# A change to a kernel

A Trainium2 kernel in raw Bass. Each change is traced through the code before it is run; then its result is given, and at the end why.

## The inputs

From the reference program:

~~~python
D_MODEL = 1024
BATCH = 1
SEQ = 512
DEPTH = 1
HG_WIDTH = D_MODEL // 2
HG_HEAD_DIM = 128
HG_HEADS = HG_WIDTH // HG_HEAD_DIM
ML_WIDTH = D_MODEL - HG_WIDTH
ML_V_DIM = 128
ML_HEADS = ML_WIDTH // ML_V_DIM
ML_QK_DIM = ML_V_DIM // 2
D_MIX = HG_WIDTH + ML_WIDTH
CONV_WIDTH = 4
D_FF = 2816
CHUNK = 64
EPS = 1e-6
SPLIT_SIZES = (HG_WIDTH, HG_WIDTH, HG_WIDTH, HG_WIDTH,
               ML_HEADS * ML_QK_DIM, ML_HEADS * ML_QK_DIM,
               ML_WIDTH, ML_WIDTH,
               ML_HEADS, ML_HEADS)
D_IN = 4 * HG_WIDTH + 2 * ML_HEADS * ML_QK_DIM + 2 * ML_WIDTH + 2 * ML_HEADS
PLE_DIM = 256
FFN_RES_WEIGHT = 0.5
NORM_EPS = 1e-6
Q_BLOCK = 128
MLA_HEADS = 8
MLA_NOPE = 64
MLA_ROPE = 32
MLA_QK = MLA_NOPE + MLA_ROPE
MLA_V = 64
Q_LORA = 384
KV_LORA = 256
ROPE_BASE = 10000.0
SB_HEADS = 8
SB_HEAD_DIM = 64
SB_WIDTH = SB_HEADS * SB_HEAD_DIM
MLA_WIDTH = MLA_HEADS * MLA_V
COL_CQ = Q_LORA
COL_CKV = KV_LORA
COL_KROPE = MLA_ROPE
COL_SB = 3 * SB_WIDTH
def setup_inputs(seed=0):
    out = dict(first_inputs(seed))
    for name, value in second_inputs(seed + 1).items():
        if name != "x":
            out[name + "_2"] = value
    return out
def setup_inputs(seed=0):
    import zlib
    import numpy as np
    out = dict(_drawn_inputs(seed))
    spreads = {}
    factors = {'conv_b': 4.801,
     'ffn1_norm_2': 8.0,
     'mix_norm_2': 8.0,
     'q_latent_norm_2': 8.0,
     'kv_latent_norm_2': 8.0,
     'q_head_norm_2': 8.0,
     'k_head_norm_2': 8.0,
     'ffn2_norm_2': 23.198,
     'ple_norm_2': 64.0,
     'p_2': 2.772,
     'w_ple_gate_2': 4.148,
     'w_ple_proj_2': 2.77}
    for name, (base, spread) in spreads.items():
        noise = np.random.default_rng([zlib.crc32(name.encode()), seed]).standard_normal(out[name].shape)
        drawn = base * np.exp(spread * noise) if base else spread * noise
        out[name] = __import__('jax').numpy.asarray(drawn.astype(out[name].dtype))
    for name, factor in factors.items():
        out[name] = (out[name] * factor).astype(out[name].dtype)
    return out
~~~

## The kernel

This version passes the check below. Parts that the changes do not touch are left out, as marked.

~~~python
import numpy as np
import concourse.bass as bass
from concourse import mybir
from concourse.alu_op_type import AluOpType as ALU
F32 = mybir.dt.float32
F32R = mybir.dt.float32r
I32 = mybir.dt.int32
U32 = mybir.dt.uint32
BF16 = mybir.dt.bfloat16
ACT = mybir.ActivationFunctionType
AX = mybir.AxisListType
P = 128
T = 512
NT = T // P
D = 1024
KD = D // P
# ... lines 17 to 19 left out
HEADS = 4
# ... lines 21 to 25 left out
AH = 8
NOPE, ROPE, QK, HV = 64, 32, 96, 64
KCQ, KCKV = 3, 2
# ... lines 29 to 32 left out
C_ID, C_ONE, C_LE, C_LT, C_NSUF, C_NONE, C_NGT, C_NGE, C_LEVEL = (i * P for i in range(9))
LEVELS = (1, 2, 4, 8, 16, 32)
# ... lines 35 to 46 left out
CAUSAL = [(i, i * P, P, i * P) for i in range(NT)] + [(0, P, 3 * P, T), (2, 3 * P, P, T + 3 * P), (1, 2 * P, 2 * P, 2 * T)]
N_CAUSAL = 2 * T + 2 * P
def causal_column(i, j):
    if i == j:
        return i * P
    return next(c + j * P - t0 for (n, t0, w, c) in CAUSAL[NT:] if n == i)
# ... lines 53 to 61 left out
CHUNKS = ([("ffn1_in", i) for i in range(2 * KF)] + [("ffn1_out", i) for i in range(KF)]
# ... lines 63 to 69 left out
NUMBER = {c: n for n, c in enumerate(CHUNKS)}
# ... lines 71 to 84 left out
OUT_FACTOR = (0.5, 1.0, 0.5, 0.5, 1.0, 0.5)
LATE = (0, 2, 3, 4, 5, 6)
class Box:
    def __init__(self, nc, a, out):
        self.nc, self.a, self.out = nc, a, out
        at = (nc.sbuf_base + 63) // 64 * 64
# ... lines 91 to 104 left out
        self.sc = [place(f"scratch{i}", T, F32, at + i * T * 4) for i in range(7)]
        at += 7 * T * 4
        self.scf = place("scratch_f32", 7 * T, F32, scratch_at)
# ... lines 108 to 118 left out
        self.big = place("work", 2 * KF * T, F32, at)
        self.psum = nc.alloc_psum_tensor("psum", [P, 8 * T], F32)
        self.ps = [self.psum[:, b * T:(b + 1) * T] for b in range(8)]
        self.y_ss, self.y_r, self.x_ss, self.x_r = (self.misc[:, NT * n:NT * (n + 1)] for n in range(4))
        self.half = self.misc[:, 16:16 + NT]
# ... lines 124 to 128 left out
        self.gains_loaded, self.p_loaded, self.stored = sem("gains_loaded"), sem("p_loaded"), sem("stored")
        self.w_landed = [sem(f"w_landed{s}") for s in range(RAW)]
        self.w_split, self.w_used = sem("w_split"), sem("w_used")
# ... lines 132 to 141 left out
        self.proj_scaled = sem("proj_scaled")
# ... lines 143 to 148 left out
        self.turned, self.turned_copied = sem("turned"), sem("turned_copied")
# ... lines 150 to 158 left out
        self.lat_sq, self.lat_summed, self.lat_scaled = sem("lat_sq"), sem("lat_summed"), sem("lat_scaled")
        self.lat_hi, self.lat_lo, self.gate_sig = sem("lat_hi"), sem("lat_lo"), sem("gate_sig")
        self.rope_gains_loaded, self.rope_ready = sem("rope_gains_loaded"), sem("rope_ready")
        self.kr_turned, self.kr_step = sem("kr_turned"), sem("kr_step")
        self.up_done, self.head_sq, self.head_summed = sem("up_done"), sem("head_sq"), sem("head_summed")
        self.head_root, self.head_inv, self.head_normed = sem("head_root"), sem("head_inv"), sem("head_normed")
        self.head_rot, self.head_roped = sem("head_rot"), sem("head_roped")
        self.head_turned, self.head_copied, self.v_copied = sem("head_turned"), sem("head_copied"), sem("v_copied")
        self.masks_done = sem("masks_done")
        self.z_logits, self.z_copied, self.z_act, self.soft_dve = sem("z_logits"), sem("z_copied"), sem("z_act"), sem("soft_dve")
        self.soft_hi, self.soft_lo, self.soft_summed = sem("soft_hi"), sem("soft_lo"), sem("soft_summed")
        self.z_added, self.z_weights, self.z_values, self.z_out = sem("z_added"), sem("z_weights"), sem("z_values"), sem("z_out")
        self.logits_done, self.row_max, self.neg_max = sem("logits_done"), sem("row_max"), sem("neg_max")
        self.probs_done, self.rs_inv, self.divided = sem("probs_done"), sem("rs_inv"), sem("divided")
        self.p_turned, self.p_copied, self.o_values, self.o_out = sem("p_turned"), sem("p_copied"), sem("o_values"), sem("o_out")
# ... lines 174 to 177 left out
    def cst(self, c, n=P, rows=slice(0, P)):
        return self.const[rows, c:c + n]
# ... lines 180 to 248 left out
    pool, H = k.nc.gpsimd, Heads(k)
# ... lines 250 to 386 left out
def pe_causal_values(pe, out, v, w):
    blocks = sorted(CAUSAL, key=lambda x: (x[0], x[1]))
    for n, (i, t0, width, c) in enumerate(blocks):
        m = pe.matmul(out[:, t0:t0 + width], v(i), w[:, c:c + width], start=n == 0, stop=n == len(blocks) - 1, skip_group_check=True)
    return m
def state(k, c, h):
    at = 8 * T + (c - 1) * HEADS * P if c <= 4 else 24 * T + (c - 5) * HEADS * P
# ... lines 394 to 400 left out
        self.S = k.scf[:, T:5 * T]
# ... lines 402 to 413 left out
def pe_gated_mixer(k):
# ... lines 415 to 472 left out
    def logits(h):
        rows = slice((h % 2) * ML_QK, (h % 2 + 1) * ML_QK)
        qh, kh = tile(g.mqk, h // 2)[rows, :], tile(g.mqk, 2 + h // 2)[rows, :]
        if h:
            pe.wait_ge(k.decayed, h)
            pe.wait_ge(k.weighed, h)
        else:
            pe.wait_ge(k.turned_copied, 9)
            pe.wait_ge(k.seq_dve, 7)
            pe.wait_ge(k.conv_silu, 1)
        pe.matmul(k.ps[3], k.const[0:HEADS, C_SEL + h * P:C_SEL + (h + 1) * P], g.M, start=True, stop=True).then_inc(k.m_spread, 1)
        for (i, t0, n, c) in ML_CAUSAL:
            m = pe.matmul(k.psum[:, c:c + n], kh[:, i * P:(i + 1) * P], qh[:, t0:t0 + n], start=True, stop=True)
        m.then_inc(k.qk_product, 1)
    def values(h):
        E, sum_w = g.E[h % 2], k.ps[7][:, 128:128 + HEADS * NT]
        pe.wait_ge(k.masked, h + 1)
        if h:
            pe.wait_ge(k.hd_copied, HEADS + h)
        else:
            pe.wait_ge(k.cols_done, 1)
        for n, (i, t0, width, c) in enumerate(sorted(ML_CAUSAL)):
            m = pe.matmul(k.ps[6][:, t0:t0 + width], g.mv[:, (h * NT + i) * P:(h * NT + i + 1) * P], E[:, c:c + width],
                          start=n == 0, stop=n == NT - 1, skip_group_check=True)
        m.then_inc(k.hd_out, 1)
        for j in range(NT):
            for i in range(j + 1):
                c = ML_BASE[i] + (j - i) * P
                m = pe.matmul(sum_w[:, h * NT + j:h * NT + j + 1], E[:, c:c + P], k.cst(C_ONE, 1), start=i == 0, stop=i == j)
        m.then_inc(k.den_done, 1)
# ... lines 503 to 598 left out
ROPE_ROWS = slice(NOPE, QK)
def pe_attention_mixer(k):
    pe = k.nc.tensor
    pe_enter(k, 4, "proj_in")
    for i in range(2, 34):
        if i >= 4:
            pe.wait_ge(k.proj_scaled, i - 3)
        pe_dense(k, "proj_in", i, CHUNK_BANK[i % 4])
        if i == 8:
            pe_latent_sums(k, 0, KCQ, 0)
        elif i == 11:
# ... lines 610 to 618 stand in the diff
    pe_merge(k)
def pe_latent_sums(k, first, count, bank):
    pe = k.nc.tensor
    for t in range(count):
        pe.wait_ge(k.lat_sq, first + t + 1)
        pe.matmul(k.ps[bank], k.cst(C_ONE), k.sc[1 + t % 2][:, :], start=t == 0, stop=t == count - 1).then_inc(k.lat_summed, 1)
def pe_turn_key_rope(k):
    pe = k.nc.tensor
    pe.wait_ge(k.proj_scaled, KCQ + KCKV + 1)
    x = tile(k.big, KCQ + KCKV)[ROPE_ROWS, :]
    for i in range(NT):
        m = pe.transpose(k.ps[2][:, i * ROPE:(i + 1) * ROPE], x[:, i * P:(i + 1) * P], k.const[ROPE_ROWS, C_ID + NOPE:C_ID + QK])
    m.then_inc(k.kr_turned, 1)
UNITS = 16
LAG = 3
class Unit:
    def __init__(self, k, u):
        self.is_q, self.g, self.i = u % 2 == 0, u // 8, u % 8 // 2
        self.name = "q_up" if self.is_q else "kv_up"
        self.tiles, self.first = (KCQ, 0) if self.is_q else (KCKV, KCQ)
        self.width = QK if self.is_q else NOPE + HV
# ... lines 640 to 647 stand in the diff
        self.turned = k.ps[4 + u % 4][0:QK, :].rearrange("p (h t) -> p h t", t=P)
        self.turned_bank = k.ps[4 + u % 4]
        at = (0 if self.is_q else KD * T) + self.g * 4 * T
        self.out = k.uf[0:QK, at:at + 4 * T].rearrange("p (h t) -> p h t", t=T)[:, :, self.i * P:(self.i + 1) * P]
        self.gain = k.misc[0:QK, 128:129] if self.is_q else k.misc[0:QK, 129:130]
        self.v = k.B(0).rearrange("p (m i c) -> p m i c", i=NT, c=HV)[:, 4 * self.g:4 * self.g + 4, self.i, :]
def wait_up(k, eng, u):
    if u % 8 >= 6:
        eng.wait_ge(k.w_used, NUMBER[Unit(k, u).name, u // 8] + 1)
    else:
        eng.wait_ge(k.up_done, u // 8 * 6 + u % 8 + 1)
def pe_up(k, u):
# ... lines 660 to 663 left out
    if u >= 4:
        pe.wait_ge(k.head_normed, u - 3)
# ... lines 666 to 672 left out
    m.then_inc(k.w_used if U.i == 3 else k.up_done, 1)
def pe_turn_unit(k, u):
    pe, U = k.nc.tensor, Unit(k, u)
    pe.wait_ge(k.head_roped, u + 1)
    if u >= 4:
        pe.wait_ge(k.head_copied, u - 3)
    for j in range(4):
        m = pe.transpose(U.turned_bank[0:QK, j * P:(j + 1) * P], U.x[:, j * QK:(j + 1) * QK], k.cst(C_ID))
    m.then_inc(k.head_turned, 1)
def pe_make_heads(k):
    pe = k.nc.tensor
    pe.wait_ge(k.lat_hi, KCQ + KCKV)
    pe.wait_ge(k.lat_lo, KCQ + KCKV)
    pe.wait_ge(k.proj_scaled, 34)
    pe.wait_ge(k.turned_copied, TURNED + 1)
    for u in range(UNITS):
        pe_up(k, u)
        if u >= LAG:
            pe_turn_unit(k, u - LAG)
    pe_turn_unit(k, UNITS - LAG)
def half(h):
    return slice(h % 2 * HV, (h % 2 + 1) * HV)
class Heads:
    def __init__(self, k):
        row = lambda t, n: t[:, n * N_CAUSAL:(n + 1) * N_CAUSAL]
        self.Q = [tile(k.uf, h) for h in range(AH)]
        self.K = [tile(k.uf, KD + h) for h in range(AH)]
        self.v, self.sv = k.B(0), k.big[:, 14 * T:18 * T]
# ... lines 701 to 706 stand in the diff
        self.mx, self.nb, self.rs = (k.misc[:, c:c + AH * NT] for c in (96, 130, 162))
        masks = k.sc[5][:, :].bitcast(BF16)
# ... lines 709 to 731 stand in the diff
            b = c // T
            m = pe.matmul(k.psum[:, B0 + c:B0 + c + n], lhs, rhs, start=b not in first, stop=True, skip_group_check=b in first)
            first[b] = True
            return m
# ... lines 736 to 741 stand in the diff
            pe.wait_ge(ready, h + 1)
            for c in range(0, N_CAUSAL, T):
                n = min(T, N_CAUSAL - c)
                add(c, n, H.nsuf, part[:, c:c + n])
            for c, first_from, step, blocks in SUMMED:
                if step == 0:
                    rhs = part[:, first_from:first_from + P].unsqueeze(1).broadcast_to([P, blocks, P])
                elif step == P:
# ... lines 750 to 760 stand in the diff
            n = (i + 1) * P
            pe.matmul(k.psum[:, c:c + n], H.Q[h][0:QK, i * P:(i + 1) * P], H.K[h][0:QK, 0:n], start=True, stop=True)
            m = pe.matmul(k.psum[:, c + n - P:c + n], H.id16, H.ngt16, start=False, stop=True, skip_group_check=True)
            if i in (ROWS[0][0], ROWS[-1][0]):
# ... lines 765 to 774 stand in the diff
        if h is not None:
            pe.wait_ge(k.z_weights, h + 1)
            if h:
                pe.wait_ge(k.z_out, h)
        if m is not None:
            pe.wait_ge(k.p_copied, m + 1)
            if m:
                pe.wait_ge(k.o_out, m)
        last = len(CAUSAL_BLOCKS) - 1
# ... lines 784 to 790 stand in the diff
        if h is not None:
# ... lines 792 to 812 stand in the diff
        n, hi, lo = k.pair("branch", j)
        pe.wait_ge(k.w_split, 2 * n + 2)
        b = 2 * (j % 2)
# ... lines 816 to 822 stand in the diff
                if j == 0:
                    pe.wait_ge(k.pair_hi, KD + PAIRS.index(kk) + 1)
                    if kk in COMPLETE[AH]:
                        pe.wait_ge(k.last_lo, COMPLETE[AH].index(kk) + 1)
                    else:
                        pe.wait_ge(k.pair_lo, KD + PAIRS.index(kk) + 1)
                m = mm3(pe, k.ps[b + part], hi, lo, slice(kk * P, (kk + 1) * P), tile(k.uhi, kk), tile(k.ulo, kk), t == 0, t == 3)
        m.then_inc(k.w_used, 1)
    def ready(kk):
        pe.wait_ge(k.merge_lo, kk + 1)
    def free(i):
        if i == 0:
            pe.wait_ge(k.p_copied, AH)
        elif i == 1:
            pe.wait_ge(k.z_out, AH)
            pe.wait_ge(k.o_out, AH)
# ... lines 839 to 842 left out
def pe_embed(k):
    pe = k.nc.tensor
    def gate(h, c, tiles):
# ... lines 846 to 861 left out
        if NT - 1 in tiles:
            m.then_inc(k.w_used, 1)
    def proj(h):
# ... lines 865 to 867 left out
        for i in range(NT):
# ... lines 869 to 876 left out
            m.then_inc(k.e_proj if i < NT - 1 else k.w_used, 1)
# ... lines 878 to 911 left out
def act_post_gain(k, st):
    k.nc.scalar.dma_start(k.post[:, :], k.a["post_gain"][st:st + 1, :].broadcast_to([P, D])).then_inc(k.post_loaded, 16)
# ... lines 914 to 919 left out
def act_root_x(k, s, i):
    act = k.nc.scalar
    act.wait_ge(k.x_squared, NT * s + i + 1)
    act.activation(k.x_r[:, i:i + 1], k.x_ss[:, i:i + 1], ACT.Sqrt, bias=k.eps[0], scale=1.0 / D).then_inc(k.x_root, 1)
def act_diag(k, i):
    act = k.nc.scalar
    act.wait_ge(k.x_inv, i + 1)
    act.activation(k.diag[:, i * P:(i + 1) * P], k.cst(C_ID), ACT.Copy, scale=k.x_r[:, i:i + 1]).then_inc(k.x_diag, 1)
def act_roots(k, s):
    act = k.nc.scalar
    act.wait_ge(k.x_squared, NT * (s + 1))
    act.activation(factors(k, s), k.x_ss, ACT.Sqrt, bias=k.eps[0], scale=1.0 / D).then_inc(k.factor_root, 1)
# ... lines 932 to 935 left out
def act_square_y(k, st, i):
    act, f = k.nc.scalar, 1.0 / OUT_FACTOR[st] ** 2
    scale = factors(k, st)[:, i:i + 1] if st in LATE else 1.0
# ... lines 939 to 949 left out
        act.activation(pair_of(k.uhi, t, p), turned_pair(k, p, t), ACT.Copy, scale=pre_gain(k, s, t)).then_inc(k.u_hi, 1)
# ... lines 951 to 1025 left out
def act_gated_mixer(k):
    act, g, m = k.nc.scalar, Gated(k), k.misc
    H = HEADS
# ... lines 1029 to 1035 left out
    def take(i, function=None):
        act.wait_ge(k.w_used, NUMBER["mix_in", i] + 1)
        to = k.sc[5][:, :] if i == 28 else g.filled(i)
        if i == 20:
            act.wait_ge(k.kv_done, NC - 1)
        elif i in (12, 24):
# ... lines 1042 to 1054 left out
    def turned(to, first):
        for h in range(H):
            act.wait_ge(k.turned, first + h + 1)
            act.copy(tile(to, h), k.ps[6 + h % 2]).then_inc(k.turned_copied, 1)
# ... lines 1059 to 1089 left out
    act.activation(m[:, 64:64 + H * NC], g.G.rearrange("p (c t) -> p c t", t=CH)[:, :, CH - 1], ACT.Exp).then_inc(k.ends_done, 1)
# ... lines 1091 to 1099 left out
    act.activation(lf, z, ACT.Abs).then_inc(k.seq_act, 1)
    act.wait_ge(k.seq_act, 1)
    act.activation(lf, lf, ACT.Exp, scale=-1.0).then_inc(k.seq_act, 1)
    act.wait_ge(k.seq_act, 2)
    act.activation(lf, lf, ACT.Ln, bias=1.0).then_inc(k.seq_act, 1)
# ... lines 1105 to 1109 left out
    act.activation(z, z, ACT.Exp, scale=-1.0).then_inc(k.seq_act, 1)
# ... lines 1111 to 1117 left out
    act.copy(m[:, 64:64 + 2 * NT * H], k.ps[6][:, 0:2 * NT * H]).then_inc(k.cols_done, 1)
    take(23)
    act.wait_ge(k.turned, TURNED)
    act.copy(g.mv, k.psum[:, 0:4 * T]).then_inc(k.turned_copied, 1)
# ... lines 1122 to 1128 left out
        for i, t0, n, c in ML_CAUSAL:
# ... lines 1130 to 1132 left out
    def pair_hi(n, src):
        act.wait_ge(k.hd_gated, n + 1)
        act.copy(g.hi(n), src).then_inc(k.pair_hi, 1)
# ... lines 1136 to 1160 left out
def act_attention_mixer(k):
    act = k.nc.scalar
    def latent_squares(first, count):
        for n in range(count):
            act.wait_ge(k.proj_scaled, first + n + 1)
            if n == 2:
                act.wait_ge(k.lat_summed, first + 1)
            if n < 2 and first:
                act.wait_ge(k.lat_summed, first)
            act.activation(k.sc[1 + n % 2][:, :], tile(k.big, first + n), ACT.Square).then_inc(k.lat_sq, 1)
    def latent_hi(t):
        act.wait_ge(k.lat_scaled, t + 1)
        act.copy(LAT_HI(k, t), tile(k.big, t)).then_inc(k.lat_hi, 1)
    def gate(i):
        act.wait_ge(k.proj_scaled, i + 1)
        act.activation(tile(k.big, i), tile(k.big, i), ACT.Sigmoid).then_inc(k.gate_sig, 1)
    latent_squares(0, KCQ)
    act_root(k, "ql", k.sc[3][:, :])
    for n in range(KCQ):
        latent_hi(n)
    gate(18)
    latent_squares(KCQ, KCKV)
    gate(19)
    act_root(k, "kl", k.sc[3][:, :])
    latent_hi(KCQ)
    gate(20)
# ... lines 1187 to 1193 stand in the diff
    act_attend(k)
    for j in range(KD):
        x = k.sc[j % 2][:, :]
        act.wait_ge(k.merge_dve, 3 * (j + 1))
        act.copy(tile(k.hhi, j), x).then_inc(k.merge_hi, 1)
    act_out(k, 4)
def act_rope_tables(k):
    act = k.nc.scalar
    act.wait_ge(k.rope_step, ROPE_STEPS)
    for t in (k.sc[5][:, 0:64], k.sc[5][:, 128:192]):
        act.activation(t, t, ACT.Sin).then_inc(k.rope_tables, 1)
def act_make_heads(k):
    act = k.nc.scalar
    act.dma_start(k.misc[0:QK, 128:130], k.a["head_gains"]).then_inc(k.gains_loaded, 16)
    act.preload_act_table(ACT.Sqrt)
    def root(u):
        U = Unit(k, u)
        act.wait_ge(k.head_summed, u + 1)
        bias = k.eps[0] if U.is_q else k.misc[:, 26 + U.i:27 + U.i]
        act.activation(U.r, U.r, ACT.Sqrt, bias=bias, scale=1.0 / QK).then_inc(k.head_root, 1)
    def out(u):
        U = Unit(k, u)
        act.wait_ge(k.head_turned, u + 1)
        if u == 0:
            act.wait_ge(k.gains_loaded, 16)
# ... lines 1219 to 1235 stand in the diff
        s, zh = H.soft[h % 2], H.z[h % 2]
        act.wait_ge(k.z_logits, h + 1)
        if h >= 2:
            act.wait_ge(k.z_values, h - 1)
        act.copy(zh, k.psum[:, 0:N_CAUSAL]).then_inc(k.z_copied, 1)
# ... lines 1241 to 1251 stand in the diff
            act.wait_ge(k.p_turned, h)
        for n, (i, c) in enumerate(ROWS):
            x = h * NT + i
            a = act.activation(H.probs[:, c:c + (i + 1) * P], k.psum[:, c:c + (i + 1) * P], ACT.Exp,
# ... lines 1256 to 1264 stand in the diff
                act.wait_ge(k.o_out, 2 * n + 2)
            else:
# ... lines 1267 to 1284 stand in the diff
def act_embed(k):
    act = k.nc.scalar
    act.wait_ge(k.p_loaded, 16)
    at = k.scf[:, 3 * T:5 * T]
    for t in range(2):
        act.copy(tile(k.hhi, t), tile(at, t)).then_inc(k.p_hi, 1)
    for h in range(2):
        for i in range(NT):
            if i < NT - 1:
                act.wait_ge(k.e_gate, 3 * h + i + 1)
            else:
                act.wait_ge(k.w_used, NUMBER["embed", 5 * h + 3] + 1)
# ... lines 1297 to 1300 left out
            act.activation(e_buffer(k, i), k.ps[GATE_BANK[i]], ACT.Sigmoid, scale=factors(k, 6)[:, i:i + 1]).then_inc(k.e_sig, 1)
# ... lines 1302 to 1313 left out
def dve_norm(k, name, dst, src, n):
    dve = k.nc.vector
    dve.tensor_scalar(dst, src, 1.0 / n, EPS, ALU.mult, ALU.add).then_inc(k.norm_var, 1)
    dve.wait_ge(k.norm_root, NORM[name])
    dve.reciprocal(dst, dst).then_inc(k.norm_inv, 1)
def dve_diag(k, name, cols, diag):
    d3 = diag[:, :].rearrange("p (i t) -> p i t", i=NT)
    ident = k.cst(C_ID).unsqueeze(1).broadcast_to([P, NT, P])
    k.nc.vector.tensor_tensor(d3, ident, cols.unsqueeze(2).broadcast_to([P, NT, P]), ALU.mult).then_inc(k.diag_done, 1)
# ... lines 1323 to 1327 left out
def dve_factors(k, s):
# ... lines 1329 to 1331 left out
    if s in (3, 5):
        wait_factors(k, dve, s)
        dve.tensor_scalar(k.half, factors(k, s), 0.5, None, ALU.mult).then_inc(k.factor_half, 1)
# ... lines 1335 to 1349 left out
def dve_post(k, st, i):
# ... lines 1351 to 1354 left out
    scale = factors(k, st)[:, i:i + 1] if st in LATE else 1.0
    dve.scalar_tensor_tensor(out=y, in0=y, scalar=scale, in1=k.post[:, :], op0=ALU.mult, op1=ALU.mult).then_inc(k.t_done, 1)
def dve_update(k, st, i):
    dve, x = k.nc.vector, x_tile(k, i)
    if st < 3:
# ... lines 1360 to 1364 left out
        dve.scalar_tensor_tensor(out=x, in0=out_tile(k, i), scalar=r, in1=x, op0=ALU.mult, op1=ALU.add).then_inc(k.x_updated, 1)
    else:
# ... lines 1367 to 1369 left out
        scale = k.half[:, i:i + 1] if OUT_FACTOR[st] == 0.5 else OUT_FACTOR[st]
        dve.scalar_tensor_tensor(out=x, in0=out_tile(k, i), scalar=scale, in1=x, op0=ALU.mult, op1=ALU.add).then_inc(k.x_updated, 1)
# ... lines 1372 to 1420 left out
def dve_gated_mixer(k):
    dve, g, m = k.nc.vector, Gated(k), k.misc
    H = HEADS
    dve.wait_ge(k.bias_loaded, 16)
    dve.wait_ge(k.consts_loaded, 16)
    q, kk, logf, G, S = g.q, g.kk, g.logf, g.G, g.S
# ... lines 1427 to 1443 left out
    last = len(LEVELS)
# ... lines 1445 to 1453 left out
    def exponents(n):
        w = g.item(n)
        if n == KEYS_ITEM:
            dve.wait_ge(k.g_done, 1)
            dve.tensor_tensor(w.rearrange("p (c t) -> p c t", t=CH), G3[:, :, CH - 1:CH].broadcast_to([P, H * NC, CH]),
                              G3, ALU.subtract).then_inc(k.expo_in, 1)
            return
        if n == 3:
            dve.wait_ge(k.turned, H)
        elif n > 3:
            dve.wait_ge(k.scored, n - 3)
        size = LEVELS[n - 2]
        g4, w4 = cut(G, size), cut(w, size)
        g_end = g4[:, :, 0, size - 1:size].broadcast_to([P, H * T // (2 * size), size])
        dve.tensor_tensor(w4[:, :, 0, :], g_end, g4[:, :, 0, :], ALU.subtract)
        dve.tensor_tensor(w4[:, :, 1, :], g4[:, :, 1, :], g_end, ALU.subtract).then_inc(k.expo_in, 1)
# ... lines 1470 to 1479 left out
    def keep(n):
# ... lines 1481 to 1485 left out
        mask = k.cst(C_LEVEL + (n - 1) * P if n else C_ID).bitcast(U32).unsqueeze(1).broadcast_to([P, 4 * NT, P])
# ... lines 1487 to 1536 left out
    dve.tensor_scalar(z, k.sc[5][32:32 + H, :], m[0:H, 129:130], None, ALU.add).then_inc(k.seq_dve, 1)
    dve.tensor_scalar(li, li, m[0:H, 128:129], None, ALU.add).then_inc(k.seq_dve, 1)
# ... lines 1539 to 1544 left out
    dve.tensor_tensor_scan(B, ones, lf, 0.0, ALU.mult, ALU.add).then_inc(k.seq_dve, 1)
# ... lines 1546 to 1552 left out
    dve.tensor_tensor(z, B, M, ALU.add).then_inc(k.seq_dve, 1)
# ... lines 1554 to 1560 left out
    def scale(n, name, o, gain):
# ... lines 1562 to 1579 left out
    def weigh(h):
        E = g.E[h % 2]
        dve.wait_ge(k.decayed, h + 1)
        dve.wait_ge(k.qk_product, h + 1)
        dve.scalar_tensor_tensor(out=E[:, 0:N_CAUSAL], in0=E[:, 0:N_CAUSAL], scalar=1.0, in1=k.psum[:, 0:N_CAUSAL],
                                 op0=ALU.min, op1=ALU.mult).then_inc(k.weighed, 1)
        dve.wait_ge(k.weighed, h + 1)
        diagonals = E[:, 0:3 * T].rearrange("p (i t) -> p i t", t=T)[:, :, 0:P]
        dve.tensor_tensor(diagonals, diagonals, lower.unsqueeze(1).broadcast_to([P, 3, P]), ALU.mult)
        fourth = E[:, T + 3 * P:2 * T]
        dve.tensor_tensor(fourth, fourth, lower, ALU.mult).then_inc(k.masked, 1)
# ... lines 1591 to 1630 left out
    for h in range(H):
        scale(H + h, "ml", g.ml_out, "mlstm_norm")
        if h:
            left(H + h - 1, g.ml_out)
        wait_filled(k, dve, 24 + h)
# ... lines 1636 to 1644 stand in the diff
    ang, n, t = (k.sc[5][:, c:c + 64] for c in (0, 64, 128))
    ang3 = ang.rearrange("p (i f) -> p i f", i=NT)
    edge, magic = 3.1415925, 1.5 * 2.0 ** 23
    c1 = 6.28125
    c2 = float(np.floor((2 * np.pi - c1) * 2 ** 22) / 2 ** 22)
    c3 = 2 * np.pi - c1 - c2
    if part == 0:
        dve.wait_ge(k.positions_loaded, 16)
        pos = k.misc[:, 204:204 + NT].bitcast(I32).unsqueeze(2).broadcast_to([P, NT, ROPE // 2])
# ... lines 1654 to 1658 left out
        dve.tensor_scalar(n, ang, 1.0 / (2 * np.pi), magic, ALU.mult, ALU.add).then_inc(k.rope_step, 1)
        dve.wait_ge(k.rope_step, 3)
        dve.tensor_scalar(n, n, -magic, None, ALU.add).then_inc(k.rope_step, 1)
    elif part == 1:
        for i, c in enumerate((c1, c2, c3)):
            dve.wait_ge(k.rope_step, 4 + i)
            dve.scalar_tensor_tensor(out=ang, in0=n, scalar=-c, in1=ang, op0=ALU.mult, op1=ALU.add).then_inc(k.rope_step, 1)
        dve.wait_ge(k.rope_step, 7)
        dve.tensor_scalar(t, ang, float(np.pi / 2), None, ALU.add).then_inc(k.rope_step, 1)
    else:
# ... lines 1669 to 1671 left out
        dve.tensor_tensor(t, t, n, ALU.add).then_inc(k.rope_step, 1)
# ... lines 1673 to 1691 left out
def dve_attention_mixer(k):
    dve = k.nc.vector
    def latent_norm(name, first, count, bank):
        dve.wait_ge(k.lat_summed, first + count)
        dve_norm(k, name, k.sc[3][:, :], k.ps[bank], count * P)
        dve.wait_ge(k.norm_inv, NORM[name])
    def latent(t, name, n):
        x = tile(k.big, t)
        dve.scalar_tensor_tensor(out=x, in0=x, scalar=k.par(name, n), in1=k.sc[3][:, :], op0=ALU.mult, op1=ALU.mult).then_inc(k.lat_scaled, 1)
        dve.wait_ge(k.lat_hi, t + 1)
        dve.tensor_tensor(LAT_LO(k, t), x, LAT_HI(k, t).bitcast(F32), ALU.subtract).then_inc(k.lat_lo, 1)
    dve.wait_ge(k.factor_copied, LATE.index(4) + 1)
    for i in range(34):
        dve.wait_ge(k.w_used, NUMBER["proj_in", i] + 1)
        dve.scalar_tensor_tensor(out=tile(k.big, i), in0=k.ps[CHUNK_BANK[i % 4]], scalar=HV ** -0.5 if 6 <= i < 10 else 1.0,
                                 in1=k.diag[:, :], op0=ALU.mult, op1=ALU.mult).then_inc(k.proj_scaled, 1)
        if i == 9:
            latent_norm("ql", 0, KCQ, 0)
            latent(0, "q_latent", 0)
        elif i == 10:
            latent(1, "q_latent", 1)
            latent(2, "q_latent", 2)
        elif i == 13:
            dve_key_rope(k)
        elif i == 15:
            dve_masks(k)
        elif i == 19:
            latent_norm("kl", KCQ, KCKV, 1)
# ... lines 1720 to 1725 stand in the diff
    dve_out(k, 4)
def key_rope(k):
    return k.sc[5][:, 256:256 + P], k.sc[4][:, 0:P], k.sc[4][:, P:2 * P]
def dve_key_rope(k):
    dve, f = k.nc.vector, ROPE // 2
    out, x, t = key_rope(k)
    sums, bias = k.misc[:, 22:26], k.misc[:, 26:30]
    x3, t3, out3 = (a.rearrange("p (i f) -> p i f", i=NT) for a in (x, t, out))
    straight, swapped = rope_table(k, 1, 0), rope_table(k, 1, 1)
    dve.wait_ge(k.kr_turned, 1)
# ... lines 1736 to 1740 left out
    dve.tensor_tensor(out3, x3, straight, ALU.mult).then_inc(k.kr_step, 1)
# ... lines 1742 to 1745 left out
    dve.tensor_reduce(sums, x3, AX.X, ALU.add).then_inc(k.kr_step, 1)
    dve.wait_ge(k.kr_step, 4)
    dve.tensor_scalar(bias, sums, 1.0 / QK, EPS, ALU.mult, ALU.add).then_inc(k.kr_step, 1)
def dve_masks(k):
    dve, H = k.nc.vector, Heads(k)
    for to, c in ((H.id16, C_ID), (H.ngt16, C_NGT), (H.nge16, C_NGE)):
        dve.tensor_copy(to, k.cst(c)).then_inc(k.masks_done, 1)
def dve_make_heads(k):
    dve, H, f = k.nc.vector, Heads(k), ROPE // 2
    def sums(u):
        U = Unit(k, u)
        dve.wait_ge(k.head_sq, u + 1)
        dve.tensor_reduce(U.r, U.sq.rearrange("p (h c) -> p h c", c=U.normed), AX.X, ALU.add).then_inc(k.head_summed, 1)
    def norm(u):
        U = Unit(k, u)
# ... lines 1761 to 1768 left out
        x3 = U.x3
        dve.tensor_tensor(x3[:, :, 0:U.normed], U.heads[:, :, 0:U.normed], r3.broadcast_to([P, 4, U.normed]), ALU.mult).then_inc(k.head_normed, 1)
        if U.is_q:
            straight, swapped = (rope_table(k, 0, n)[:, U.i, :].unsqueeze(1).broadcast_to([P, 4, ROPE]) for n in range(2))
            a, b = U.rot
            dve.wait_ge(k.head_normed, u + 1)
# ... lines 1775 to 1777 left out
            dve.tensor_tensor(b[:, :, f:ROPE], x3[:, :, NOPE:NOPE + f], swapped[:, :, f:ROPE], ALU.mult)
            dve.tensor_tensor(a, x3[:, :, NOPE:QK], straight, ALU.mult).then_inc(k.head_rot, 1)
            dve.wait_ge(k.head_rot, u // 2 + 1)
            dve.tensor_tensor(x3[:, :, NOPE:QK], a, b, ALU.add).then_inc(k.head_roped, 1)
        else:
            kr = key_rope(k)[0][:, U.i * ROPE:(U.i + 1) * ROPE].unsqueeze(1).broadcast_to([P, 4, ROPE])
            dve.tensor_tensor(x3[:, :, NOPE:QK], kr, r3.broadcast_to([P, 4, ROPE]), ALU.mult).then_inc(k.head_roped, 1)
    for u in range(UNITS):
        sums(u)
        if u:
            norm(u - 1)
# ... lines 1789 to 1801 stand in the diff
            if n == 1:
                dve.wait_ge(k.logits_done, 2 * h + 2)
            x = h * NT + i
            d = dve.tensor_reduce(H.mx[:, x:x + 1], k.psum[:, c:c + (i + 1) * P], AX.X, ALU.max)
        d.then_inc(k.row_max, 1)
        dve.wait_ge(k.row_max, h + 1)
        hs = slice(h * NT, (h + 1) * NT)
        dve.tensor_scalar(H.nb[:, hs], H.mx[:, hs], -QK ** -0.5, None, ALU.mult).then_inc(k.neg_max, 1)
    def turned(h):
        dve.wait_ge(k.p_turned, h + 1)
# ... lines 1812 to 1818 stand in the diff
        dve.tensor_copy(H.o[4 + h // 2][half(h), :], k.ps[7][half(h), :]).then_inc(k.z_out, 1)
# ... lines 1820 to 1831 stand in the diff
    def divide(h):
        hs = slice(h * NT, (h + 1) * NT)
        dve.wait_ge(k.probs_done, h + 1)
        dve.reciprocal(H.rs[:, hs], H.rs[:, hs]).then_inc(k.rs_inv, 1)
    def last_pairs():
# ... lines 1837 to 1859 stand in the diff
    dve = k.nc.vector
    dve.wait_ge(k.gate_sig, 16)
    for j in range(KD):
        x, y, b = k.sc[j % 2][:, :], k.sc[2 + j % 2][:, :], 2 * (j % 2)
        dve.wait_ge(k.w_used, NUMBER["branch", j] + 1)
        dve.tensor_tensor(x, k.ps[b], tile(k.big, GATE_AT + j), ALU.mult).then_inc(k.merge_dve, 1)
        dve.tensor_tensor(y, k.ps[b + 1], tile(k.big, GATE_AT + KD + j), ALU.mult).then_inc(k.merge_dve, 1)
        dve.wait_ge(k.merge_dve, 3 * j + 2)
        dve.tensor_tensor(x, x, y, ALU.add).then_inc(k.merge_dve, 1)
# ... lines 1869 to 1871 left out
def dve_embed(k):
    dve = k.nc.vector
    dve.wait_ge(k.p_loaded, 16)
    at = k.scf[:, 3 * T:5 * T]
    for t in range(2):
        dve.wait_ge(k.p_hi, t + 1)
        dve.tensor_tensor(tile(k.hlo, t), tile(at, t), tile(k.hhi, t).bitcast(F32), ALU.subtract).then_inc(k.p_lo, 1)
    for h in range(2):
        for i in range(NT):
# ... lines 1881 to 1884 left out
            else:
                dve.wait_ge(k.w_used, NUMBER["embed", 5 * h + 4] + 1)
            dve.tensor_tensor(g, g, k.ps[PROJ_BANK[i]], ALU.mult).then_inc(k.e_mul, 1)
            dve.wait_ge(k.e_mul, NT * h + i + 1)
            dve.tensor_tensor(x, x, g, ALU.add).then_inc(k.x_final, 1)
# ... lines 1890 to 1981 left out
        "branch": np.concatenate([lhs_tiles(f["w_branch_mla_2"][0]), lhs_tiles(f["w_branch_sb_2"][0])], axis=2),
# ... lines 1983 to 1998 left out
~~~

## The check

Each version is built for the chip and then run in the instruction-level simulator with its race detector on. The run must end, and the outputs must be finite and agree with the reference within bounds. A version can fail by a data race, a semaphore race, a deadlock, NaN or inf, wrong values, a read of memory that it has not written, or a refusal by the build. The simulator fills memory that was never written with NaN and refuses most reads of bytes that still belong to an earlier tile.

## Change 1, to the kernel above

~~~diff
--- before.py
+++ after.py
@@ -610,9 +610,14 @@
             pe_turn_key_rope(k)
         elif i == 18:
             pe_latent_sums(k, KCQ, KCKV, 1)
-        elif i == 26:
+        elif i == 21:
+            pe.wait_ge(k.proj_scaled, 11)
             pe.wait_ge(k.norm_var, NORM["kl"])
             pe.wait_ge(k.kr_step, 1)
+            pe.wait_ge(k.masks_done, 3)
+            pe_stick_logits(k, 0)
+        elif i == 27:
+            pe.wait_ge(k.z_copied, 1)
             pe_turn(k, k.big[:, 14 * T:18 * T], 0, 4 * NT)
     pe_make_heads(k)
     pe_attend(k)
@@ -640,8 +645,9 @@
         self.normed = QK if self.is_q else NOPE
         self.bank = k.ps[u % 4][:, 0:4 * self.width]
         self.heads = self.bank.rearrange("p (h c) -> p h c", c=self.width)
-        self.sq = k.sc[u % 2][:, 0:4 * self.normed]
-        self.x = k.sc[2 + u % 3][:, 0:4 * QK]
+        self.sq = k.ps[4 + u % 4][:, 0:4 * self.normed]
+        at = N_CAUSAL + u % 3 * 4 * QK
+        self.x = k.scf[:, at:at + 4 * QK]
         self.x3 = self.x.rearrange("p (h c) -> p h c", c=QK)
         self.rot = [k.sc[6][:, n * P:(n + 1) * P].rearrange("p (h c) -> p h c", c=ROPE) for n in range(2)]
         self.r = k.misc[:, 32 + 4 * u:36 + 4 * u]
@@ -701,6 +707,7 @@
         self.sq, self.sk = [tile(k.big, 6 + n) for n in range(4)], [tile(k.big, 10 + n) for n in range(4)]
         self.probs, turned, *self.z = (row(k.big[:, (KF + LATENT_AT) * T:], n) for n in range(4))
         self.turned = [[(0, N_CAUSAL, turned)], [(0, 2 * T, k.big[:, 4 * T:6 * T]), (2 * T, N_CAUSAL, k.diag[:, 0:N_CAUSAL - 2 * T])]]
+        self.z_first = [(0, 2 * T, k.big[:, 4 * T:6 * T]), (2 * T, N_CAUSAL, k.sc[6][:, T // 2:T // 2 + N_CAUSAL - 2 * T])]
         self.soft = [row(k.scf, n) for n in range(2)]
         free = NUMBER["branch", 0] % PAIR
         self.soft_hi, self.soft_lo = k.split_sums[(free + 1) % PAIR][:, :], k.split_sums[(free + 2) % PAIR][:, :]
@@ -709,23 +716,28 @@
         self.id16, self.ngt16, self.nge16 = (masks[:, n * P:(n + 1) * P] for n in range(3))
         self.nsuf, self.none = k.sums_lhs[:, 0:P], k.sums_lhs[:, P:2 * P]
         self.o = self.sk + self.sq
+    def z_pieces(self, h):
+        return [(0, N_CAUSAL, self.z[h % 2])] if h else self.z_first
+    def z_at(self, h, c, n):
+        return next(x[:, c - a:c - a + n] for a, b, x in self.z_pieces(h) if a <= c and c + n <= b)
     def turned_at(self, h, c, n):
         return next(x[:, c - a:c - a + n] for a, b, x in self.turned[h % 2] if a <= c and c + n <= b)
-COMPLETE = {3: [0], 4: [4], 5: [1, 5], 6: [6], 7: [2], 8: [7, 3]}
+COMPLETE = {4: [0, 4], 5: [5], 6: [1], 7: [6, 2], 8: [7, 3]}
 PAIRS = [n for h in sorted(COMPLETE) for n in COMPLETE[h]]
 CAUSAL_BLOCKS = sorted(CAUSAL, key=lambda x: (x[0], x[1]))
+A0, B0 = 0, 3 * T
+def pe_stick_logits(k, h):
+    pe, H = k.nc.tensor, Heads(k)
+    pe.matmul(k.psum[:, A0:A0 + T], H.id16, H.nge16.unsqueeze(1).broadcast_to([P, NT, P]), start=True, stop=False, skip_group_check=True)
+    for i, t0, n, c in CAUSAL:
+        m = pe.matmul(k.psum[:, A0 + c:A0 + c + n], H.sk[h // 2][half(h), i * P:(i + 1) * P], H.sq[h // 2][half(h), t0:t0 + n],
+                      start=c in (T, 2 * T), stop=True, skip_group_check=True)
+    m.then_inc(k.z_logits, 1)
 def pe_attend(k):
     pe, H = k.nc.tensor, Heads(k)
-    A0, B0 = 0, 3 * T
     def stick_logits(h):
-        if h:
-            pe.wait_ge(k.probs_done, h)
-        else:
-            pe.wait_ge(k.masks_done, 5)
-            pe.wait_ge(k.head_normed, UNITS - 1)
-        for i, t0, n, c in CAUSAL:
-            m = pe.matmul(k.psum[:, A0 + c:A0 + c + n], H.sk[h // 2][half(h), i * P:(i + 1) * P], H.sq[h // 2][half(h), t0:t0 + n], start=True, stop=True)
-        m.then_inc(k.z_logits, 1)
+        pe.wait_ge(k.probs_done, h)
+        pe_stick_logits(k, h)
     def stick_sums(h):
         first = {}
         def add(c, n, lhs, rhs):
@@ -736,6 +748,7 @@
         if h:
             pe.wait_ge(k.p_copied, h)
         else:
+            pe.wait_ge(k.masks_done, 5)
             pe.wait_ge(k.head_normed, UNITS)
             pe.wait_ge(k.head_copied, UNITS)
         for part, ready in ((H.soft_hi, k.soft_hi), (H.soft_lo, k.soft_lo)):
@@ -750,11 +763,13 @@
                     rhs = part[:, first_from:first_from + blocks * P]
                 else:
                     rhs = part.rearrange("p (b t) -> p b t", t=step)[:, :, first_from:first_from + P]
-                add(c, blocks * P, H.none, rhs)
-        m = add(0, T, H.id16, H.nge16.unsqueeze(1).broadcast_to([P, NT, P]))
+                m = add(c, blocks * P, H.none, rhs)
         m.then_inc(k.soft_summed, 1)
     def logits(h):
-        pe.wait_ge(k.z_copied, h + 1)
+        if h:
+            pe.wait_ge(k.z_copied, h + 1)
+        else:
+            pe.wait_ge(k.head_normed, UNITS - 1)
         if h % 4 == 0:
             pe.wait_ge(k.head_copied, 8 + 2 * h)
         for i, c in ROWS:
@@ -765,10 +780,11 @@
                 m.then_inc(k.logits_done, 1)
     def transpose(h):
         pe.wait_ge(k.divided, h + 1)
-        pe.wait_ge(k.z_added, h + 1)
+        if h < AH - 1:
+            pe.wait_ge(k.z_added, h + 1)
         for i, c in ROWS:
             for j in range(i + 1):
-                to = B0 + causal_column(j, i)
+                to = turned_bank(h) + causal_column(j, i)
                 m = pe.transpose(k.psum[:, to:to + P], H.probs[:, c + j * P:c + (j + 1) * P], k.cst(C_ID))
         m.then_inc(k.p_turned, 1)
     def values(h, m):
@@ -784,7 +800,7 @@
         for n, (i, t0, width, c) in enumerate(CAUSAL_BLOCKS):
             if h is not None:
                 v = H.sv[:, ((h // 2) * NT + i) * P + h % 2 * HV:((h // 2) * NT + i) * P + (h % 2 + 1) * HV]
-                z = pe.matmul(k.ps[7][half(h), t0:t0 + width], v, H.z[h % 2][:, c:c + width], start=n == 0, stop=n == last, skip_group_check=True)
+                z = pe.matmul(k.ps[7][half(h), t0:t0 + width], v, H.z_at(h, c, width), start=n == 0, stop=n == last, skip_group_check=True)
             if m is not None:
                 v = H.v[:, (m * NT + i) * HV:(m * NT + i + 1) * HV]
                 o = pe.matmul(k.ps[6][half(m), t0:t0 + width], v, H.turned_at(m, c, width), start=n == 0, stop=n == last, skip_group_check=True)
@@ -792,21 +808,24 @@
             z.then_inc(k.z_values, 1)
         if m is not None:
             o.then_inc(k.o_values, 1)
-    for h in range(AH):
-        stick_logits(h)
-        if h:
+    logits(0)
+    for u in range(UNITS - LAG + 1, UNITS):
+        pe_turn_unit(k, u)
+    stick_sums(0)
+    stick_logits(1)
+    for h in range(1, AH):
+        if h > 1:
+            stick_logits(h)
             stick_sums(h - 1)
-        else:
-            for u in range(UNITS - LAG + 1, UNITS):
-                pe_turn_unit(k, u)
         logits(h)
-        if h:
-            transpose(h - 1)
-            values(h - 1, h - 2 if h > 1 else None)
+        transpose(h - 1)
+        values(h - 1, h - 2 if h > 1 else None)
     stick_sums(AH - 1)
     transpose(AH - 1)
-    values(AH - 1, AH - 2)
-    values(None, AH - 1)
+    values(None, AH - 2)
+    values(AH - 1, AH - 1)
+def turned_bank(h):
+    return B0 if h < AH - 1 else A0
 def pe_merge(k):
     pe = k.nc.tensor
     for j in range(KD):
@@ -816,7 +835,7 @@
         if j >= 2:
             pe.wait_ge(k.merge_dve, 3 * (j - 2) + 2)
         else:
-            pe.wait_ge(k.probs_done, AH)
+            pe.wait_ge(k.p_copied, AH)
         for part in (1, 0):
             for t in range(4):
                 kk = 4 * part + t
@@ -1187,7 +1206,9 @@
     latent_hi(KCQ + 1)
     for i in range(21, 34):
         gate(i)
-        if i == 28:
+        if i == 21:
+            act_stick_first(k)
+        elif i == 28:
             act.wait_ge(k.turned, TURNED + 1)
             act.copy(k.big[:, 14 * T:18 * T], k.psum[:, 0:4 * T]).then_inc(k.turned_copied, 1)
     act_make_heads(k)
@@ -1219,17 +1240,43 @@
         act.activation(U.out, U.turned, ACT.Copy, scale=U.gain).then_inc(k.head_copied, 1)
     for u in range(UNITS):
         U = Unit(k, u)
+        if u >= LAG + 1:
+            out(u - LAG - 1)
         wait_up(k, act, u)
-        if u >= 2:
-            act.wait_ge(k.head_summed, u - 1)
         act.activation(U.sq.rearrange("p (h c) -> p h c", c=U.normed), U.heads[:, :, 0:U.normed], ACT.Square).then_inc(k.head_sq, 1)
         if not U.is_q:
             act.copy(U.v, U.heads[:, :, NOPE:NOPE + HV]).then_inc(k.v_copied, 1)
-        if u >= LAG + 1:
-            out(u - LAG - 1)
         root(u)
+    act_soft_hi(k, 0)
     for u in range(UNITS - LAG - 1, UNITS):
         out(u)
+def act_stick_first(k):
+    act, H = k.nc.scalar, Heads(k)
+    s = H.soft[0]
+    act.preload_act_table_set("natural_log_exp_and_others")
+    act.wait_ge(k.z_logits, 1)
+    act.wait_ge(k.lat_lo, KCQ + KCKV)
+    act.wait_ge(k.lat_summed, KCQ + KCKV)
+    act.wait_ge(k.kr_turned, 1)
+    for a, b, x in H.z_first:
+        m = act.copy(x, k.psum[:, A0 + a:A0 + b])
+    m.then_inc(k.z_copied, 1)
+    act.wait_ge(k.z_copied, 1)
+    for a, b, x in H.z_first:
+        m = act.activation(s[:, a:b], x, ACT.Abs)
+    m.then_inc(k.z_act, 1)
+    act.wait_ge(k.z_act, 1)
+    act.activation(s, s, ACT.Exp, scale=-1.0).then_inc(k.z_act, 1)
+    act.wait_ge(k.z_act, 2)
+    act.activation(s, s, ACT.Ln, bias=1.0).then_inc(k.z_act, 1)
+def act_soft_hi(k, h):
+    act, H = k.nc.scalar, Heads(k)
+    act.wait_ge(k.soft_dve, h + 1)
+    if h:
+        act.wait_ge(k.soft_summed, h)
+    else:
+        act.wait_ge(k.w_used, NUMBER["branch", 0])
+    act.copy(H.soft_hi, H.soft[h % 2]).then_inc(k.soft_hi, 1)
 def act_attend(k):
     act, H = k.nc.scalar, Heads(k)
     def stick_logits(h):
@@ -1241,11 +1288,13 @@
         act.wait_ge(k.z_copied, h + 1)
         if h >= 2:
             act.wait_ge(k.soft_lo, h - 1)
-        elif h == 0:
+        else:
             act.wait_ge(k.head_turned, UNITS)
         act.activation(s, zh, ACT.Abs).then_inc(k.z_act, 1)
         act.wait_ge(k.z_act, 3 * h + 1)
         act.activation(s, s, ACT.Exp, scale=-1.0).then_inc(k.z_act, 1)
+        act.wait_ge(k.z_act, 3 * h + 2)
+        act.activation(s, s, ACT.Ln, bias=1.0).then_inc(k.z_act, 1)
     def exponents(h):
         act.wait_ge(k.neg_max, h + 1)
         if h:
@@ -1256,9 +1305,10 @@
                                bias=H.nb[:, x:x + 1], scale=QK ** -0.5, accum_out=H.rs[:, x:x + 1])
         a.then_inc(k.probs_done, 1)
     def weigh(h):
-        zh = H.z[h % 2]
         act.wait_ge(k.z_added, h + 1)
-        act.activation(zh, zh, ACT.Exp).then_inc(k.z_weights, 1)
+        for a, b, x in H.z_pieces(h):
+            m = act.activation(x, x, ACT.Exp)
+        m.then_inc(k.z_weights, 1)
     def pairs(h):
         for n in COMPLETE.get(h, ()):
             if n < 4:
@@ -1267,18 +1317,12 @@
                 act.wait_ge(k.z_out, 2 * n - 6)
             act.copy(tile(k.uhi, n), H.o[n]).then_inc(k.pair_hi, 1)
     act.preload_act_table_set("natural_log_exp_and_others")
-    for h in range(AH):
-        s = H.soft[h % 2]
+    exponents(0)
+    for h in range(1, AH):
         stick_logits(h)
-        act.wait_ge(k.z_act, 3 * h + 2)
-        act.activation(s, s, ACT.Ln, bias=1.0).then_inc(k.z_act, 1)
-        if h:
-            weigh(h - 1)
+        weigh(h - 1)
         exponents(h)
-        act.wait_ge(k.soft_dve, 2 * (h + 1))
-        if h:
-            act.wait_ge(k.soft_summed, h)
-        act.copy(H.soft_hi, s).then_inc(k.soft_hi, 1)
+        act_soft_hi(k, h)
         pairs(h)
     weigh(AH - 1)
     pairs(AH)
@@ -1636,9 +1680,6 @@
         gated(H + h, g.ml_out, g.mo)
     left(2 * H - 1, g.ml_out)
     dve_out(k, 1)
-def dve_mask(k, x, mask):
-    x3 = x[:, 0:T].rearrange("p (i t) -> p i t", t=P)
-    return k.nc.vector.tensor_tensor(x3, x3, k.cst(mask).unsqueeze(1).broadcast_to([P, NT, P]), ALU.mult)
 ROPE_PARTS = 3
 def dve_rope_tables(k, part):
     dve = k.nc.vector
@@ -1720,6 +1761,8 @@
             latent(3, "kv_latent", 0)
         elif i == 20:
             latent(4, "kv_latent", 1)
+        elif i == 25:
+            dve_softplus(k, 0)
     dve_make_heads(k)
     dve_attend(k)
     dve_merge(k)
@@ -1789,13 +1832,20 @@
     norm(UNITS - 1)
     for to, c in ((H.nsuf, C_NSUF), (H.none, C_NONE)):
         dve.tensor_copy(to, k.cst(c)).then_inc(k.masks_done, 1)
+def dve_softplus(k, h):
+    dve, H = k.nc.vector, Heads(k)
+    s = H.soft[h % 2]
+    dve.wait_ge(k.z_act, 3 * h + 3)
+    for a, b, x in H.z_pieces(h):
+        m = dve.scalar_tensor_tensor(out=s[:, a:b], in0=x, scalar=0.0, in1=s[:, a:b], op0=ALU.max, op1=ALU.add)
+    m.then_inc(k.soft_dve, 1)
 def dve_attend(k):
     dve, H = k.nc.vector, Heads(k)
-    B0 = 3 * T
     def add_sums(h):
-        zh = H.z[h % 2]
         dve.wait_ge(k.soft_summed, h + 1)
-        dve.tensor_tensor(zh, zh, k.psum[:, B0:B0 + N_CAUSAL], ALU.add).then_inc(k.z_added, 1)
+        for a, b, x in H.z_pieces(h):
+            m = dve.tensor_tensor(x, x, k.psum[:, B0 + a:B0 + b], ALU.add)
+        m.then_inc(k.z_added, 1)
     def maxima(h):
         dve.wait_ge(k.logits_done, 2 * h + 1)
         for n, (i, c) in enumerate(ROWS):
@@ -1812,7 +1862,7 @@
         if h >= 2:
             dve.wait_ge(k.o_values, h - 1)
         for a, b, x in H.turned[h % 2]:
-            d = dve.tensor_copy(x[:, 0:b - a], k.psum[:, B0 + a:B0 + b])
+            d = dve.tensor_copy(x[:, 0:b - a], k.psum[:, turned_bank(h) + a:turned_bank(h) + b])
         d.then_inc(k.p_copied, 1)
     def stick_out(h):
         dve.wait_ge(k.z_values, h + 1)
@@ -1820,12 +1870,6 @@
     def mla_out(h):
         dve.wait_ge(k.o_values, h + 1)
         dve.tensor_copy(H.o[h // 2][half(h), :], k.ps[6][half(h), :]).then_inc(k.o_out, 1)
-    def softplus(h):
-        s, zh = H.soft[h % 2], H.z[h % 2]
-        dve.wait_ge(k.z_act, 3 * h + 3)
-        dve.scalar_tensor_tensor(out=s, in0=zh, scalar=0.0, in1=s, op0=ALU.max, op1=ALU.add).then_inc(k.soft_dve, 1)
-        dve.wait_ge(k.soft_dve, 2 * h + 1)
-        dve_mask(k, s, C_LT).then_inc(k.soft_dve, 1)
     def split(h):
         dve.wait_ge(k.soft_hi, h + 1)
         dve.tensor_tensor(H.soft_lo, H.soft[h % 2], H.soft_hi.bitcast(F32), ALU.subtract).then_inc(k.soft_lo, 1)
@@ -1837,23 +1881,23 @@
         for n in COMPLETE[AH]:
             dve.wait_ge(k.pair_hi, KD + PAIRS.index(n) + 1)
             dve.tensor_tensor(tile(k.ulo, n), H.o[n], tile(k.uhi, n).bitcast(F32), ALU.subtract).then_inc(k.last_lo, 1)
-    for h in range(AH):
-        if h:
-            add_sums(h - 1)
+    split(0)
+    maxima(0)
+    divide(0)
+    for h in range(1, AH):
+        add_sums(h - 1)
         maxima(h)
-        softplus(h)
-        if h:
-            turned(h - 1)
+        dve_softplus(k, h)
+        turned(h - 1)
+        divide(h)
         split(h)
-        divide(h)
-        if h:
-            stick_out(h - 1)
-            if h > 1:
-                mla_out(h - 2)
+        stick_out(h - 1)
+        if h > 1:
+            mla_out(h - 2)
     add_sums(AH - 1)
     turned(AH - 1)
+    mla_out(AH - 2)
     stick_out(AH - 1)
-    mla_out(AH - 2)
     mla_out(AH - 1)
     last_pairs()
 def dve_merge(k):
~~~

### Trace

1. Hunks in order.
- PE `i == 21`: waits, then `pe_stick_logits(k, 0)` in banks 0-2. `pe_turn` moves to `i == 27` behind `z_copied` 1.
- `Unit.sq`: now bank 4+u%4. `Unit.x`: now scf from 1280.
- `z_first`: big tiles 4-5 and sc[6][256:512]. `z_pieces` and `z_at` are added, `COMPLETE` is reordered.
- `pe_stick_logits` adds `nge16` under the logits. `stick_sums` drops it.
- `logits(0)` leads. The last transpose goes to A0, and the final `values` calls are regrouped.
- `pe_merge` waits `p_copied`.
- ACT: `act_stick_first`, reordered `out`, no `head_summed` guard before the square, `act_soft_hi`.
- DVE: `dve_softplus` at i=25, mask multiply removed, loop reordered.

2. Start flags. The mask matmul covers bank 0 with `start=True`. Diagonals c=0,128,256,384 have start False and add to it. c=512 starts bank 1, and c=512+384 follows with its bits cleared, so it overwrites. c=1024 starts bank 2. Every column is right. All 128 output partitions are written each time.

3. Does the mask still work in softplus? A masked logit is hugely negative, so exp(-|z|)=0, ln(1)=0, max(z,0)=0 and soft is 0, as `C_LT` gave. z keeps the mask through `add_sums`, so its weight is 0. The mask is therefore needed once only. `m = add(...)` ends on the last summed block and signals `soft_summed`.

4. Early logits operands. sq[0] is tile 6 and sk[0] tile 10; `proj_scaled` 11 covers both. `masks_done` 3 covers id16 and nge16. Bank 1 is freed by `norm_var` for "kl", bank 0 by the earlier "ql" norm, bank 2 by `kr_step` 1, the wait the old turn used. `CHUNK_BANK` is left out; the old `pe_turn` used banks 0-3 amid the same projections.

5. Early ordering. ACT reaches `act_stick_first` after `gate(21)`, needing `proj_scaled` 22. PE issued chunk 21 before the logits, so that is met. `lat_lo` 5 comes from DVE i=20, needing `lat_hi` 5, issued earlier on ACT. PE at 27 waits `z_copied` 1, and DVE at 25 waits `z_act` 3. Neither closes a cycle.

6. What did z_first hold? Tile 4 is the last latent: `lat_lo` 5 closes DVE's read and, through `lat_hi` 5, ACT's. Tile 5 is the rope key, read by PE and closed by `kr_turned` 1. soft[0] covers sc[0], sc[1] and sc[2][0:256]; the squares there are closed by `lat_summed` 5. sc[6][256:512] lies beyond `rot` (0:256). The placement of `rope_table` is left out, so a clash with it cannot be excluded from printed lines.

7. Unit.x spans 1280 to 1280+3*384=2432, clear of soft[0] (ends 1280) and of sc[5] (starts 2560). Its end in sc[4] is column 384, as before. soft[1] spans 1280-2560, and ACT waits `head_turned` 16 before writing it.

8. Squares in PSUM: fp32 written by ACT and read by DVE is legal, 384 columns in one bank. Could sq(4) land on live data in bank 4? `out(0)` precedes it on ACT's FIFO, and `root(0)` already waited `head_summed` 1. PE's turn of unit 4 waits `head_roped` 5, which follows `head_root` 5, which follows `head_summed` 5. For sq(0), `up_done` 1 follows PE's wait on `proj_scaled` 34, so DVE no longer reads banks 4-7. u=15: `out(11)` needs `head_turned` 12, issued by PE at u=14 and depending on DVE `norm(11)`; `sums(12)` before it needs only sq(12). The chain moves.

9. Switch to attention. `logits(0)` waits `head_normed` 15, so units 12-14 in banks 0-2 are read; unit 13's V copy precedes its root on ACT. `head_copied` 8 covers heads 0-3. PE then turns 14 and 15 and waits in `stick_sums(0)` for `head_copied` 16, `soft_hi` 1 and `soft_lo` 1. ACT gives `soft_hi` before `out(12..15)`, DVE gives `split(0)` then `maxima(0)`, ACT `exponents(0)`, then PE `stick_logits(1)` gets `probs_done` 1. probs may overlie the latents, but `logits_done` follows all `pe_up` on PE.

10. h=1. ACT copies z[1], reaches `z_act` 6, `weigh(0)` on `z_added` 1, `exponents(1)` on `p_turned` 1. DVE does `add_sums(0)`, `maxima(1)`, softplus, `turned(0)`, `divide(1)` on `probs_done` 2, `split(1)` on `soft_hi` 2. ACT's `soft_hi` needs `soft_dve` 2 and `soft_summed` 1, both earlier. `divide` before `split` adds no cycle, as `exponents(1)` does not need `split(1)`.

11. Reuse of tiles 4-5 by `turned(1)` at h=2: DVE passed `z_values` 1 in `stick_out(0)` at h=1, so z_first is dead. z[0] at h=2 waits `z_values` 1. soft[0] at h=2 waits `soft_lo` 1. The middle trip h=4 waits `soft_lo` 3 and `z_values` 3, the same pattern.

12. COMPLETE. h=4 takes n=0 (`o_out` 2) and n=4 (`z_out` 2), produced by DVE at h=3 and h=2. h=7 takes n=6 (`z_out` 6) and n=2 (`o_out` 6). The latter comes from `mla_out(5)` in DVE trip 7, after `split(7)`, whose `soft_hi` 8 precedes `pairs(7)`. If uhi overlies Q, every n is at most its h, so that Q is spent. Pool's loop is left out.

13. Tail. `transpose(7)` writes banks 0-2. `divided` 8 follows `probs_done` 8, so the exponents have read them; `add_sums(7)` reads banks 3-5, disjoint. DVE: `turned(7)` on `o_values` 6, then `mla_out(6)` on `o_values` 7 from `values(None, 6)`, then `values(7,7)` with `z_out` 7 and `o_out` 7. No cycle. Merge waits `p_copied` 8; bank 3 is also freed, since `z_weights` 8, awaited in `values`, follows `z_added` 8.

14. One hardware doubt: a 128-row mask matmul and 64-row logit matmuls share bank 0. The Trainium skill's PSUM page reports collisions for different row tiles of one tiling mode. The 64-row products of one head all use the same rows, and the mask uses the full array, so that case is not formed as measured. The Trainium skill does not say what a mix of modes does.

15. Weighing. No printed line gives a fault. The riskiest new access is z_first over tiles 4-5, closed by `act.wait_ge(k.lat_lo, KCQ + KCKV)` and `act.wait_ge(k.kr_turned, 1)`. The residual risk is the unseen tenant of sc[6][256:512], which would give wrong values or a race. The forecast is a pass.

Verdict before the run: it passes the check (chance of passing: 72 in 100).

### Result

The version failed with a data race.

~~~text
RaceCondition: Single-core race (core 0)
WRITE(psum) without proper synchronization with prior op READ(psum) which is Activation instruction #426, but this WRITE is only synchronized with Activation instructions through #423.
Prior Instruction I-15049 : ACT Activation wait:S[gains_loaded]>=16 out=[dt.float32@u_f32_80_set:[[8192, 96], [512, 4], [1, 128]]] in=[dt.float32@psum_set+2048:[[4096, 96], [1, 512]], 0, dt.float32@misc_51_set+128:[[256, 96], [1, 1]], 0] func=ActivationFunctionType.Copy  update:S[head_copied]++1
Current Instruction I-15051 : ACT Activation wait:S[up_done]>=5 out=[dt.float32@psum_set+2048:[[4096, 128], [1, 384]]] in=[dt.float32@psum_set:[[4096, 128], [1, 384]], 0, 1, 0] func=ActivationFunctionType.Square  update:S[head_sq]++1
~~~

## Trying a fix

The message names two ACT instructions on bank 4. The prior one, I-15049, is `out(0)`: a Copy that reads columns 2048 to 2559 and increments `head_copied`. The current one, I-15051, is the Square of unit 4, whose `U.sq` now is `k.ps[4 + u % 4]`, columns 2048 to 2431. Its wait, `up_done` 5, covers only PE's product, and what ACT has already awaited reaches its own instruction #423, not the read #426. Queue order, on which step 8 relied, does not count as completion. The changed `self.sq` line set this off, and every unit from 4 to 15 has the same pair. The square must wait for `head_copied` u - 3. Placed after `out(u - LAG - 1)`, one wait covers them all and keeps the squares in PSUM.

~~~diff
--- before.py
+++ after.py
@@ -1243,4 +1243,5 @@
         if u >= LAG + 1:
             out(u - LAG - 1)
+            act.wait_ge(k.head_copied, u - LAG)
         wait_up(k, act, u)
         act.activation(U.sq.rearrange("p (h c) -> p h c", c=U.normed), U.heads[:, :, 0:U.normed], ACT.Square).then_inc(k.head_sq, 1)
~~~

For u = 4 the wait is `head_copied` 1, and for u = 15 it is 12, each the increment of the copy issued just before on ACT, so the read has ended and no cycle over engines is added. DVE's reads of older squares are already closed by `head_summed` in `root`. What remains is a hidden later fault: the attention start, the tail, Pool's unseen loop or the tenant of `sc[6]` beyond column 256. Chance of passing: 73 in 100.

The patched version passed the check.

The run confirms that waiting for `head_copied` before each square from unit 4 on clears the race and that no later fault shows in this check; the patched version was not run on a chip. The patch cures the fault and keeps the squares in PSUM. From unit 4 on it gives up any overlap of a unit's square with the `out` copy before it.

## Why change 1 failed

The race detector wants an earlier read's completion ordered before a write to the same bytes, even on one engine; the message's words "only synchronized with Activation instructions through #423" show that rule. In the passing kernel `self.sq` lay in `k.sc[u % 2]`, so `out` and the square shared no bytes, and the `head_summed` guard concerned reuse of that SBUF.

Chip harm is unclear. The Trainium skill's "ScalarE: Activation LUTs" says that back-to-back ACTIVATEs overlap by about 93 ns.

The trace in hindsight. Step 8 found the exact pair and closed it with "`out(0)` precedes it on ACT's FIFO". Issue order was taken for completion order. The two semaphores cited beside it do not help: `head_summed` 1 and `head_roped` 5 protect the square data and PE's later transpose, not ACT's read in `out(0)`.

Listing the waits between the two instructions would have shown it. In `pe_up`, the printed wait for unit 4 is `head_normed` 1, which says nothing of `out(0)`. PE's first wait on `head_copied` is in `pe_turn_unit(k, 4)`, issued after `pe_up(k, 7)`, too late for this square.

Step 15 called `z_first` over tiles 4-5 the riskiest new access and left the residual risk in `sc[6][256:512]`. The failure concerns neither, the patched version passes with both in place, and step 15's "No printed line gives a fault" is false.

To carry over. When a result moves into bytes that the same engine has just been reading, look for a wait or an explicit drain that puts the completion of that read before the new write, the wait for example on the read's own semaphore or through a chain of waits that follows it. The ScalarE queue order alone does not satisfy the race detector here.
